# A change to a kernel

A Trainium2 kernel in raw Bass. Each change is traced through the code before it is run; then its result is given, and at the end why.

## The inputs

From the reference program:

~~~python
D_MODEL = 1024
BATCH = 1
SEQ = 512
DEPTH = 1
MIX_WIDTH = D_MODEL
ATTN_WIDTH = D_MODEL // 2
GDN_WIDTH = MIX_WIDTH - ATTN_WIDTH
DIFF_HEAD_DIM = 128
DIFF_QK_DIM = DIFF_HEAD_DIM // 2
DIFF_HEADS = ATTN_WIDTH // DIFF_HEAD_DIM
ATTN_BLOCK = 128
GDN_HEAD_DIM = 128
GDN_HEADS = GDN_WIDTH // GDN_HEAD_DIM
CONV_WIDTH = 4
GDN_CHUNK = 64
IN_COLS = 3 * ATTN_WIDTH + 4 * GDN_WIDTH + 2 * GDN_HEADS
N_KEYS = 128
N_EXPERTS = N_KEYS * N_KEYS
PEER_HEADS = 8
PEER_TOPK = 16
PEER_KEY_DIM = 256
PEER_HALF = PEER_KEY_DIM // 2
PEER_BLOCK = 128
MOD_CHUNKS = 6
NORM_EPS = 1e-6
NEG_INF = -1e30
kernel_name = "hymba_diffattn_gdn_peer_layer"
_drawn_inputs = setup_inputs
def setup_inputs(seed: int = 0) -> dict:
    key = jax.random.key(seed)
    ks = jax.random.split(key, 24)
    D = D_MODEL
    def nrm(k, shape, scale):
        return jax.random.normal(k, shape, jnp.float32) * scale
    dt = jnp.exp(jax.random.uniform(ks[10], (DEPTH, GDN_HEADS), jnp.float32,
                                    minval=math.log(1e-3), maxval=math.log(1e-1)))
    return {
        "x": nrm(ks[0], (BATCH, SEQ, D), 1.0),
        "c": nrm(ks[1], (BATCH, D), 1.0),
        "w_mod": nrm(ks[2], (DEPTH, D, MOD_CHUNKS * D), 0.5 * D ** -0.5),
        "b_mod": nrm(ks[3], (DEPTH, MOD_CHUNKS * D), 0.01),
        "pre_mix_gain": 1.0 + nrm(ks[4], (DEPTH, D), 0.02),
        "post_mix_gain": 1.0 + nrm(ks[5], (DEPTH, D), 0.02),
        "pre_ffn_gain": 1.0 + nrm(ks[6], (DEPTH, D), 0.02),
        "post_ffn_gain": 1.0 + nrm(ks[7], (DEPTH, D), 0.02),
        "w_in": nrm(ks[8], (DEPTH, D, IN_COLS), D ** -0.5),
        "conv_w": nrm(ks[9], (DEPTH, CONV_WIDTH, 3 * GDN_WIDTH), CONV_WIDTH ** -0.5),
        "a_log": jnp.log(jax.random.uniform(ks[11], (DEPTH, GDN_HEADS), jnp.float32,
                                             minval=1.0, maxval=16.0)),
        "dt_bias": dt + jnp.log(-jnp.expm1(-dt)),
        "lambda_q1": nrm(ks[12], (DEPTH, DIFF_QK_DIM), 0.1),
        "lambda_k1": nrm(ks[13], (DEPTH, DIFF_QK_DIM), 0.1),
        "lambda_q2": nrm(ks[14], (DEPTH, DIFF_QK_DIM), 0.1),
        "lambda_k2": nrm(ks[15], (DEPTH, DIFF_QK_DIM), 0.1),
        "attn_norm_gain": 1.0 + nrm(ks[16], (DEPTH, DIFF_HEAD_DIM), 0.02),
        "gdn_norm_gain": 1.0 + nrm(ks[17], (DEPTH, GDN_HEAD_DIM), 0.02),
        "w_out": nrm(ks[18], (DEPTH, MIX_WIDTH, D), MIX_WIDTH ** -0.5),
        "w_query": nrm(ks[19], (DEPTH, D, PEER_HEADS * PEER_KEY_DIM), D ** -0.5),
        "sub_keys": nrm(ks[20], (DEPTH, PEER_HEADS, 2, N_KEYS, PEER_HALF), PEER_HALF ** -0.5),
        "expert_down": nrm(ks[21], (DEPTH, N_EXPERTS, D), D ** -0.5),
        "expert_up": nrm(ks[22], (DEPTH, N_EXPERTS, D), D ** -0.5),
    }
def setup_inputs(seed=0):
    import zlib
    import numpy as np
    out = dict(_drawn_inputs(seed))
    spreads = {}
    factors = {'post_ffn_gain': 8.0, 'lambda_q2': 4.591, 'gdn_norm_gain': 3.018}
    for name, (base, spread) in spreads.items():
        noise = np.random.default_rng([zlib.crc32(name.encode()), seed]).standard_normal(out[name].shape)
        drawn = base * np.exp(spread * noise) if base else spread * noise
        out[name] = __import__('jax').numpy.asarray(drawn.astype(out[name].dtype))
    for name, factor in factors.items():
        out[name] = (out[name] * factor).astype(out[name].dtype)
    return out
~~~

## The kernel

This version passes the check below. Parts that the changes do not touch are left out, as marked.

~~~python
import math
from contextlib import ExitStack
import concourse.bass as bass
from concourse import mybir
F32 = mybir.dt.float32
F32R = mybir.dt.float32r
BF16 = mybir.dt.bfloat16
I32 = mybir.dt.int32
U32 = mybir.dt.uint32
ALU = mybir.AluOpType
ACT = mybir.ActivationFunctionType
AX_X = mybir.AxisListType.X
# ... lines 13 to 16 left out
NB = SEQ // P
H = 4
# ... lines 19 to 22 left out
CJ = 64
# ... lines 24 to 31 left out
T_VA, T_Z, T_KQ, T_GDN, T_OUT, T_QUERY = 0, 4, 8, 16, 28, 36
# ... lines 33 to 58 left out
GDN_ORDER = (4, 5, 6, 7, 0, 1, 2, 3, 8, 9, 10, 11)
# ... lines 60 to 64 left out
def build(nc, x, c, mod_tiles, mod_bias_col, gain_cols, in_tiles,
# ... lines 66 to 71 left out
    with ExitStack() as ctx:
        def sem(name):
            return ctx.enter_context(nc.semaphore(name))
# ... lines 75 to 88 left out
        small = at("small", [P, 64], F32)
# ... lines 90 to 121 left out
        Tm = at("Tm", [P, NB, 512], F32)
        TT = at("TT", [P, NB, 512], F32)
        PM = at("PM", [P, NB, 512], F32)
# ... lines 125 to 150 left out
        LT = at("LT", [P, NB, 512], F32, acts)
        LM = at("LM", [P, NB, 512], F32)
        QKT = at("QKT", [P, NB, 512], F32)
        wT = at("wT", [P, NB, 512], F32)
        egT = at("egT", [P, NB, 512], F32, cursor[0] - NB * 512 * 4)
        carried = vbeta[:, 0, :]
        E = vbeta
        v_copy = {10: state, 11: vnew}
        def out_weights(n):
            if n % 4 >= 2:
                return ((whi_x, wlo_x), (whi_y, wlo_y))[n % 4 - 2]
            return (whi[:, n % SPLIT, :].rearrange("p (a n) -> p a n", a=2),
                    wlo[:, n % SPLIT, :].rearrange("p (a n) -> p a n", a=2))
        def o_hi(k):
            return act_hi[:, k, :] if k < 4 else act_lo[:, k - 4, :]
# ... lines 166 to 171 stand in the diff
            return ap.rearrange("p (h n) -> p h n", h=H)
        conv_w = mrow[:, 0:48].rearrange("p (n j) -> p n j", n=12)
        hgain = mrow[:, 48:50]
        lam_in = mrow[:, 304:560]
        lam = mrow[:, 560:564]
        eps_t = small[:, 0:1]
        ssq = small[:, 4:8]
        rstd = small[:, 8:12]
# ... lines 180 to 189 stand in the diff
        CEXP_STEPS = (2, 3, 5, 6)
        SUMS_AT = 10
        ROW_BANK = (3, 4, 5, 2)
        GRAM_BANK = (6, 0, 3, 4)
        T1_BANK = (5, 2, 3, 4)
        def g16(i):
            return gsm[:, 16 * i:16 * i + 16]
        g_last = gsm[:, 144:160]
        sums = gsm[:, 216:264]
        cum, cum_last, k_sums, q_sums = (gsm[:, 216 + 16 * i:232 + 16 * i] for i in range(4))
        o_ms = gsm[:, 176:208]
# ... lines 201 to 204 left out
        bank = [ctx.enter_context(nc.psum_tensor(f"bank{i}", [P, 512], F32)) for i in range(8)]
# ... lines 206 to 253 left out
        tokcol = small[:, 60:64]
# ... lines 255 to 257 left out
        s_used = sem("split_used")
# ... lines 259 to 301 left out
        s_mx = sem("attn_max")
# ... lines 303 to 305 left out
        s_ptc = sem("attn_transposed_copied")
        s_av = sem("attn_values")
        s_oa = sem("attn_out_copied")
        s_gcol2 = sem("gdn_log_columns")
        s_row = sem("gdn_decay_rows")
        s_du = [sem("gdn_decay_args"), sem("gdn_decay_args_transposed")]
        s_de = sem("gdn_decay_exp")
        s_kg = sem("gdn_grams")
        s_tc = sem("inv_T_transpose_copied")
        s_tm = sem("inv_T_updated")
        s_tr = sem("inv_T_transposed")
        s_t0 = sem("inv_first_T")
# ... lines 318 to 323 stand in the diff
        s_td = sem("inv_T_ready")
        s_uw = sem("gdn_uw")
        s_uwc = sem("gdn_uw_copied")
        s_t1 = sem("inv_first_T_transposed")
        s_qg = sem("q_decayed")
        s_car = sem("scan_state_decayed")
        s_osq = sem("gdn_head_squares")
        s_asq = sem("attn_head_squares_then_roots")
        s_ams = sem("attn_mean_squares_then_inverse_roots")
        s_ona = sem("attn_heads_normed")
        s_wS = sem("scan_wS")
        s_vn = sem("scan_vnew")
# ... lines 336 to 393 left out
        def _(sp):
# ... lines 395 to 422 left out
            for n in range(T_KQ, T_OUT):
                for m in range(4 * n - 16, min(4 * n - 12, 40)):
                    load_mod(m)
                load_raw(n, in_tiles[n if n < T_GDN else T_GDN + GDN_ORDER[n - T_GDN]])
            for n in range(4):
                load_raw(T_OUT + n, out_tiles[n])
# ... lines 429 to 432 left out
            for n in range(4, 8):
                load_raw(T_OUT + n, out_tiles[n])
# ... lines 435 to 449 left out
            def down_tiles(t0, count):
                with sp.Fori(0, count // 4) as i:
                    for j in range(4):
                        t = i * 4 + (t0 + j)
# ... lines 454 to 493 left out
            for b in FINISH:
                for half in range(2):
                    if b == FINISH[-1] or half == 0:
                        sp.wait_ge(s_yo[b], half + 1)
                    if b == FINISH[-1]:
                        w = slice(half * 512, (half + 1) * 512)
                        dq(out[b][:, w], yo[:, b, w]).then_inc(s_out, 16)
                    elif half == 0:
                        dq(out[b], yo[:, b, :]).then_inc(s_out, 16)
            sp.wait_ge(s_out, 16 * (NB + 1))
        @block.gpsimd
        def _(pool):
            g = nc.gpsimd
# ... lines 507 to 512 stand in the diff
                   allow_small_or_imprecise_dtypes=True)
            g.iota(iota16[:], pattern=[[1, TOPK]], base=0, channel_multiplier=0,
                   allow_small_or_imprecise_dtypes=True)
            g.iota(iotaN[:], pattern=[[1, P]], base=0, channel_multiplier=0,
                   allow_small_or_imprecise_dtypes=True)
            g.iota(tokcol, pattern=[[P, NB]], base=0, channel_multiplier=1,
                   allow_small_or_imprecise_dtypes=True)
            g.drain()
            g.affine_select(out=ident[:], in_=ident[:], compare_op=ALU.not_equal, fill=1.0, base=0,
                            pattern=[[-1, P]], channel_multiplier=1).then_inc(s_pool, 1)
            def lo(n, j):
                pool.wait_ge(s_hi, n + 1)
                g.tensor_tensor(wlo[:, j % SPLIT, :], raw[:, j % RAW, :],
                                whi[:, j % SPLIT, :].bitcast(F32), ALU.subtract).then_inc(s_lo, 1)
            def lows(t0, t1):
                with pool.Fori(0, (t1 - t0) // RAW) as i:
                    for j in range(RAW):
                        lo(i * RAW + (t0 + j), t0 + j)
            def by_head(ap):
                return ap.rearrange("p (h n) -> p h n", h=H)
            pool.wait_ge(s_lo, T_KQ)
# ... lines 534 to 539 stand in the diff
                q = qkvT[:, 0:H, t * P:(t + 1) * P]
                last = g.tensor_tensor(q, q, by_head(egT[:, t, :]), ALU.mult)
            last.then_inc(s_qg, 1)
            for n in range(T_OUT, T_OUT + 2):
                lo(n, n)
            pool.wait_ge(s_uw, NB)
            for c in range(NCH - 1):
                pool.wait_ge(s_st, c + 1)
                g.tensor_tensor(by_head(carried), by_head(state[:]),
                                g_last[:, 4 * c:4 * c + 4].unsqueeze(2).to_broadcast([P, H, P]),
                                ALU.mult).then_inc(s_car, 1)
            for n in range(T_OUT + 2, T_QUERY):
                pool.wait_ge(s_hi, n + 1)
                h, l = out_weights(n)
                g.tensor_tensor(l[:], raw[:, n % RAW, :].rearrange("p (a n) -> p a n", a=2),
                                h[:].bitcast(F32), ALU.subtract).then_inc(s_lo, 1)
            lows(T_QUERY, T_DOWN)
            for n in range(T_DOWN, T_DOWN + POOL_DOWN):
                pool.wait_ge(s_hi, n + 1)
                g.tensor_tensor(wlo4[:, n % WSLOT, :], raw[:, n % RAW, :],
                                whi4[:, n % WSLOT, :].bitcast(F32), ALU.subtract).then_inc(s_lo, 1)
# ... lines 561 to 604 left out
        def _(act):
            sc = nc.scalar
            def hi(n):
                raw_wait(act, n)
                if n >= T_DOWN:
                    sc.copy(whi4[:, n % WSLOT, :], raw[:, n % RAW, :]).then_inc(s_hi, 1)
                    return
                if n >= SPLIT:
                    act.wait_ge(s_used, n - SPLIT + 1)
                sc.copy(whi[:, n % SPLIT, :], raw[:, n % RAW, :]).then_inc(s_hi, 1)
# ... lines 615 to 629 left out
            def x_copied(k):
                act.wait_ge(s_xT, k + 1)
                sc.copy(qkvT[:, k, :], bank[k][:]).then_inc(s_xcp, 1)
            def h_made(k):
# ... lines 634 to 643 left out
                sc.copy(act_hi[:, k, :], wk[:, k % 4, :]).then_inc(s_hhi, 1)
# ... lines 645 to 654 left out
            sc.copy(baw_hi[:], baw[:]).then_inc(s_bas, 1)
# ... lines 656 to 664 left out
            def shifted(half, buf):
                for k in range(KD + 1):
# ... lines 667 to 674 left out
                    if k >= 1:
# ... lines 676 to 679 left out
                        sc.copy(act_hi[:, k - 1, :], buf[:, (k - 1) % 4, :]).then_inc(s_hhi, 1)
            hi(T_KQ)
            act.wait_ge(s_used, T_KQ - 1)
            for b in range(NB):
                sc.copy(va[:, b, :], bank[b][:]).then_inc(s_nat, 1)
            hi(T_KQ + 1)
            act.wait_ge(s_used, T_KQ)
            for b in range(NB):
                sc.activation(zs[:, b, :], bank[4 + b][:], ACT.Silu).then_inc(s_nat, 1)
            def kq_copy(n):
                act.wait_ge(s_used, n + 1)
# ... lines 691 to 706 left out
            def exps(i):
                act.wait_ge(s_mx, i + 1)
                n = (i % NB + 1) * P
                for m in range(2):
                    last = sc.activation(pr[:, i % 2, m, 0:n], pr[:, i % 2, m, 0:n], ACT.Exp,
                                         bias=asm[:, i % 2, 2 + m:3 + m],
                                         accum_out=asm[:, i % 2, 4 + m:5 + m])
                last.then_inc(s_ex, 1)
            def copy_t(i):
# ... lines 716 to 719 left out
                sc.copy(pT[:, i % 2, 0:n], bank[6][:, 0:n]).then_inc(s_ptc, 1)
            for s in range(T_OUT - SLOT0):
# ... lines 722 to 725 left out
                if s == H * NB:
                    act.wait_ge(s_used, T_OUT - 1)
                    sc.copy(v_copy[10][:], bank[T_OUT % 2][:]).then_inc(s_vc, 1)
                    act.wait_ge(s_oa, SUMS_AT + 1)
                    sc.activation(k_sums, k_sums, ACT.Ln, bias=eps_t).then_inc(s_l2r, 1)
                    act.wait_ge(s_l2, 1)
                    sc.activation(q_sums, bank[2][:, 0:16], ACT.Ln, bias=eps_t).then_inc(s_l2r, 1)
                if s < H * NB:
                    exps(s)
                if 1 <= s <= H * NB:
                    copy_t(s - 1)
                if s in (10, 14):
                    g = (s - 10) // 4
                    c0 = GDN_ORDER[4 * g]
                    act.wait_ge(s_conv, 4 * g + 4)
                    sc.activation(qkvT[:, c0:c0 + 4, :], qkvT[:, c0:c0 + 4, :],
# ... lines 742 to 747 stand in the diff
            act.wait_ge(s_gcol2, 1)
            sc.activation(g16(G_BEXP), g16(G_B), ACT.Exp)
            sc.activation(g16(G_DEC), g16(G_DEC), ACT.Exp)
            sc.activation(g_last, cum_last, ACT.Exp)
            for t in range(NB):
                act.wait_ge(s_du[0], t + 1)
                sc.activation(E[:, t, :], E[:, t, :], ACT.Exp).then_inc(s_de, 1)
            act.wait_ge(s_used, T_OUT)
            sc.copy(v_copy[11][:], bank[(T_OUT - 1) % 2][:]).then_inc(s_vc, 1)
            def first_t(t):
                act.wait_ge(s_t1, t + 1)
                sc.copy(Tm[:, t, :], bank[T1_BANK[t]][:]).then_inc(s_td, 1)
# ... lines 760 to 767 left out
                last = sc.activation(qkvT[:, 8 + h, :], qkvT[:, 8 + h, :], ACT.Silu)
                if h == H - 1:
                    last.then_inc(s_silu, 1)
            def head_squares(b, g0, junk):
                for g in range(g0, g0 + H):
                    last = sc.activation(junk[:, b, (g % H) * HD:(g % H + 1) * HD],
                                         onat[:, b, g * HD:(g + 1) * HD], ACT.Square,
                                         accum_out=o_ms[:, 8 * b + g:8 * b + g + 1])
                return last
            for n in range(6 * NB):
                t = n % NB
                act.wait_ge(s_pp, n + 1)
# ... lines 780 to 786 stand in the diff
                    first_t(n + 2)
                if n in CEXP_STEPS:
                    c_exps(CEXP_STEPS.index(n))
                if n == VK_STEPS[0]:
                    hi(T_OUT + 1)
                if n in V_STEPS:
                    silu_v(V_STEPS.index(n))
                if n in ASQ_STEPS:
                    b = ASQ_STEPS.index(n)
                    act.wait_ge(s_oa, H * NB)
                    last = head_squares(b, 0, vbeta)
                    if b == NB - 1:
                        last.then_inc(s_asq, 1)
                if n == VK_STEPS[0] + 2:
                    act.wait_ge(s_ams, 1)
                    sc.activation(heads(0), heads(0), ACT.Sqrt).then_inc(s_asq, 1)
                if 2 <= n < 5 * NB + 2:
                    m = n - 2
                    act.wait_ge(s_tr, m + 1)
                    sc.copy(TT[:, m % NB, :], bank[4 + m % 2][:]).then_inc(s_tc, 1)
            for t in range(NB):
# ... lines 808 to 810 left out
                sc.copy(u[:, t, :], bank[2 * (t % 2)][:])
                sc.copy(wT[:, t, :], bank[2 * (t % 2) + 1][:]).then_inc(s_uwc, 1)
            def gate_copy(g):
                act.wait_ge(s_gsp, g + 1)
                for half in range(2):
                    last = sc.copy((gate_m, gate_f)[g][:, half * 512:(half + 1) * 512],
# ... lines 817 to 825 left out
            for c in range(NCH):
                act.wait_ge(s_qkv, c + 1)
                sc.copy(onat[:, c, 512:1024], bank[2 + c % 2][:]).then_inc(s_oc, 1)
# ... lines 829 to 831 left out
                head_squares(c, H, TT).then_inc(s_osq, 1)
# ... lines 833 to 837 left out
            def out_hi(n):
                raw_wait(act, n)
                if n >= T_OUT + 4:
                    act.wait_ge(s_used, n - 3)
                sc.copy(out_weights(n)[0][:], raw[:, n % RAW, :].rearrange("p (a n) -> p a n", a=2)
                        ).then_inc(s_hi, 1)
            out_hi(T_OUT + 2)
            out_hi(T_OUT + 3)
            for k in range(4, KD):
                o_rounded(k)
                if k % 2 == 0:
                    out_hi(T_OUT + 2 + k // 2)
# ... lines 850 to 853 left out
            out_hi(T_OUT + 6)
            out_hi(T_OUT + 7)
# ... lines 856 to 863 left out
            for b in range(NB):
                if b < NB - 1:
                    act.wait_ge(s_yb, b + 1)
                else:
                    act.wait_ge(s_used, T_QUERY)
# ... lines 869 to 882 left out
            def scores_copied(n):
                act.wait_ge(s_qs, n + 1)
                sc.copy(S[:, :, n, :], bank[4 + n % 2][:].rearrange("p (b n) -> p b n", b=NB)
                        ).then_inc(s_S, 1)
            for n in range(16):
                act.wait_ge(s_used, T_QUERY + n + 1)
                if n >= 2:
                    act.wait_ge(s_qs, n - 1)
                sc.copy(qTs[:, n % 2, :], bank[n % 4][:]).then_inc(s_qT, 1)
# ... lines 892 to 897 left out
            def hi_of_down(i, j, t0):
                n = T_DOWN + 3 + t0 + j
                act.wait_ge(s_raw[n % RAW], i * 16 + 16 * (n // RAW + 1))
                sc.copy(whi4[:, n % WSLOT, :], raw[:, n % RAW, :]).then_inc(s_hi, 1)
            def gelu_of(i, j, t0, guarded=True):
                act.wait_ge(s_used, i * 4 + (T_DOWN + t0 + j + 1))
                if guarded:
                    act.wait_ge(s_ast[j % 2], i * 32 + 16 * ((t0 + j) // 2))
                sc.activation(aout[:, j % 2, :], bank[DOWN_BANK[j]][:], ACT.Gelu).then_inc(s_act, 1)
            def down_tiles(t0, count):
                with act.Fori(0, count // 4) as i:
                    for j in range(4):
                        hi_of_down(i, j, t0)
                        gelu_of(i, j, t0)
# ... lines 912 to 929 left out
            def round_coef(t, j):
                act.wait_ge(s_cf, t + 1)
                sc.copy(chi[:, j % WSLOT, :], coef[:, j % WSLOT, :]).then_inc(s_chi, 1)
# ... lines 933 to 937 left out
            def up_ahead(t, i, j, more):
                if more:
                    act.wait_ge(s_used, t + T_UP)
# ... lines 941 to 943 left out
                    sc.copy(whi4[:, n % WSLOT, :], raw[:, n % RAW, :]).then_inc(s_hi, 1)
# ... lines 945 to 948 left out
            def out_square(b, half):
                w = slice(half * 512, (half + 1) * 512)
# ... lines 951 to 965 left out
        def _(pe):
            mm = nc.tensor.matmul
            def split_wait(n):
                pe.wait_ge(s_lo, n + 1)
            def column_tile(slot, out_bank, h_low=None, whi=whi, wlo=wlo, between=None):
                for k in range(KD):
# ... lines 972 to 975 left out
                    w = slice(k * P, (k + 1) * P)
                    mm(out_bank[:], whi[:, slot, w], act_hi[:, k, :], start=(k == 0), stop=False)
                    mm(out_bank[:], whi[:, slot, w], act_lo[:, k, :], start=False, stop=False)
                    last = mm(out_bank[:], wlo[:, slot, w], act_hi[:, k, :], start=False,
                              stop=(k == KD - 1))
                last.then_inc(s_used, 1)
            def natural_tile(slot, q, banks):
                for b in range(NB):
                    for kk in range(2):
                        k = 2 * q + kk
                        w = slice(kk * 512, (kk + 1) * 512)
                        a = slice(b * P, (b + 1) * P)
                        mm(banks[b][:], act_hi[:, k, a], whi[:, slot, w], start=(k == 0), stop=False)
                        mm(banks[b][:], act_hi[:, k, a], wlo[:, slot, w], start=False, stop=False)
                        last = mm(banks[b][:], act_lo[:, k, a], whi[:, slot, w], start=False,
                                  stop=(k == KD - 1))
                last.then_inc(s_used, 1)
            pe.wait_ge(s_pool, 1)
            pe.wait_ge(s_ssq, 1)
            for _ in range(WARM):
                mm(bank[0][:, 0:P], ident[:], ident[:], start=True, stop=True)
# ... lines 997 to 1011 left out
            for k in range(KD):
                mm(bank[2][0:8, :], baw_hi[:, k, :], act_hi[:, k, :], start=(k == 0), stop=False)
                mm(bank[2][0:8, :], baw_hi[:, k, :], act_lo[:, k, :], start=False, stop=False)
                last = mm(bank[2][0:8, :], baw_lo[:, k, :], act_hi[:, k, :], start=False,
# ... lines 1016 to 1025 left out
            def scores(i):
# ... lines 1027 to 1033 left out
                if i >= 2:
                    pe.wait_ge(s_mx, i - 1)
                for m in range(2):
                    r = slice(m * QK, (m + 1) * QK)
                    last = mm(bank[2 + 2 * (i % 2) + m][:, 0:(b + 1) * P], qaT[r, h, b * P:(b + 1) * P],
# ... lines 1039 to 1048 left out
            def values(i):
# ... lines 1050 to 1053 left out
                if i == SUMS_AT:
                    pe.wait_ge(s_sq, 4)
                    mm(bank[7][:, P:P + 16], masks[:, M_U, :], g16(G_LOG), start=True, stop=True)
                    mm(bank[7][:, P + 16:P + 32], ones[:], g16(G_LOG), start=True, stop=True)
                    norm_sums(4, bank[7], P + 32)
                for j in range(b + 1):
                    last = mm(bank[7][:, 0:HD], pT[:, i % 2, j * P:(j + 1) * P],
                              va[:, j, h * HD:(h + 1) * HD], start=(j == 0), stop=(j == b))
                last.then_inc(s_av, 1)
            def norm_sums(c0, to, w0):
                for t in range(NB):
                    for h in range(H):
                        w = w0 + 4 * t + h
                        last = mm(to[:, w:w + 1], l2r[:, c0 + h, t * P:(t + 1) * P], ones[:, 0:1],
                                  start=True, stop=True)
                return last
            def blk(t):
                return slice(t * P, (t + 1) * P)
            def hs(h):
                return slice(h * HD, (h + 1) * HD)
            def rows_of(column, t, to):
                for h in range(H):
                    last = mm(to[:, hs(h)], g16(column)[:, 4 * t + h:4 * t + h + 1].to_broadcast([P, P]),
                              ident[:], start=True, stop=True)
                last.then_inc(s_row, 1)
            def grams():
                for t in range(NB):
# ... lines 1081 to 1084 left out
                    for h in range(H):
                        last = mm(bank[GRAM_BANK[t]][:, hs(h)], qkvT[:, 4 + h, blk(t)], qkvT[:, 4 + h, blk(t)],
                                  start=True, stop=True)
                    last.then_inc(s_kg, 1)
            for s in range(T_OUT - SLOT0):
# ... lines 1090 to 1095 left out
                if n == T_OUT - 1:
                    pe.wait_ge(s_gcol2, 1)
                    pe.wait_ge(s_mx, H * NB)
# ... lines 1099 to 1108 left out
                if s == H * NB:
                    pe.wait_ge(s_sq, 8)
                    pe.wait_ge(s_mx, H * NB - 1)
# ... lines 1112 to 1116 left out
            def first_transposes(t):
                pe.wait_ge(s_t0, t + 1)
                for h in range(H):
                    last = nc.tensor.transpose(bank[T1_BANK[t]][:, hs(h)], TT[:, t, hs(h)], ident[:])
# ... lines 1121 to 1131 left out
            def qk_products(t):
# ... lines 1133 to 1136 left out
                for h in range(H):
                    last = mm(bank[7 - t % 2][:, hs(h)], qkvT[:, 4 + h, blk(t)], qkvT[:, h, blk(t)],
                              start=True, stop=True)
                last.then_inc(s_kg, 1)
            def vk_transposes(t):
                if t == 0:
                    pe.wait_ge(s_silu, 3)
                pe.wait_ge(s_vtd, NB + t)
                for h in range(H):
                    nc.tensor.transpose(bank[6][:, hs(h)], qkvT[:, 8 + h, blk(t)], ident[:])
                for h in range(H):
                    last = nc.tensor.transpose(bank[7][:, hs(h)], qkvT[:, 4 + h, blk(t)], ident[:])
                last.then_inc(s_vt, 1)
            def level_p(n):
                t = n % NB
                pe.wait_ge(s_lm, n + 1)
                if n < NB:
                    pe.wait_ge(s_td, n + 1)
                    if n == 1:
                        pe.wait_ge(s_vc, 2)
                else:
                    pe.wait_ge(s_tm, n - NB + 1)
# ... lines 1159 to 1165 stand in the diff
                pe.wait_ge(s_pc, n + 1)
                if n < NB:
                    pe.wait_ge(s_td, min(n + 2, NB))
                else:
                    pe.wait_ge(s_tc, n - NB + 1)
# ... lines 1171 to 1177 stand in the diff
                t = n % NB
                pe.wait_ge(s_tm, n + 1)
                if n == 0:
                    pe.wait_ge(s_td, NB)
                if n >= 2:
                    pe.wait_ge(s_tc, n - 1)
                for h in range(H):
                    last = nc.tensor.transpose(bank[4 + t % 2][:, hs(h)], Tm[:, t, hs(h)], ident[:])
                last.then_inc(s_tr, 1)
            def join_p(t):
                n = 5 * NB + t
                pe.wait_ge(s_tm, 4 * NB + t + 1)
                pe.wait_ge(s_pc, n - 1)
                for h in range(H):
                    last = mm(bank[t % 2][CJ:P, h * CJ:(h + 1) * CJ], LT[:, t, h * HD + CJ:(h + 1) * HD],
                              Tm[:, t, h * HD:h * HD + CJ], start=True, stop=True)
                last.then_inc(s_pp, 1)
            def join_t(t):
                pe.wait_ge(s_pc, 5 * NB + t + 1)
                pe.wait_ge(s_tc, 4 * NB + t + 1)
                if t < 2:
                    pe.wait_ge(s_tm, 5 * NB + t - 1)
                else:
                    pe.wait_ge(s_td, NB + t - 1)
                for h in range(H):
                    last = mm(bank[2 + t % 2][0:CJ, h * CJ:(h + 1) * CJ], PM[CJ:P, t, h * CJ:(h + 1) * CJ],
                              TT[CJ:P, t, h * HD + CJ:(h + 1) * HD], start=True, stop=True)
                last.then_inc(s_tt, 1)
            for n in range(6 * NB + 1):
# ... lines 1207 to 1222 left out
                if n in VK_STEPS:
                    vk_transposes(VK_STEPS.index(n))
            for t in range(NB):
# ... lines 1226 to 1231 left out
                for h in range(H):
                    mm(bank[2 * (t % 2)][:, hs(h)], TT[:, t, hs(h)], vbeta[:, t, hs(h)], start=True, stop=True)
                for h in range(H):
                    last = mm(bank[2 * (t % 2) + 1][:, hs(h)], kbeg[:, t, hs(h)], TT[:, t, hs(h)],
                              start=True, stop=True)
                last.then_inc(s_uw, 1)
            def gate_row(g):
                for k in range(KD):
                    last = mm(bank[GATE_BANK[g] + k // 4][:, blk(k % 4)],
# ... lines 1241 to 1258 left out
            for c in range(NCH):
                pe.wait_ge(s_st, c + 1)
                for h in range(H):
                    last = mm(bank[0][:, hs(h)], wT[:, c, hs(h)], state[:, hs(h)], start=True, stop=True)
# ... lines 1263 to 1267 left out
                for h in range(H):
                    mm(bank[2 + c % 2][:, hs(h)], qkvT[:, h, blk(c)], state[:, hs(h)], start=(h == 0),
                       stop=False, skip_group_check=True)
                pe.wait_ge(s_vn, c + 1)
                if c < NCH - 1:
                    for h in range(H):
                        last = mm(bank[1][:, hs(h)], kdec[:, c, hs(h)], vnew[:, hs(h)], start=True, stop=True)
                    last.then_inc(s_kv, 1)
                for h in range(H):
                    last = mm(bank[2 + c % 2][:, hs(h)], QKT[:, c, hs(h)], vnew[:, hs(h)],
# ... lines 1278 to 1282 left out
            def out_tile(n):
                split_wait(n)
                pe.wait_ge(s_olo, 2 * (n - T_OUT) + 2)
                h, l = out_weights(n)
                for b in range(NB):
                    if n == T_OUT and b == 2:
                        pe.wait_ge(s_oc, NCH)
                    for kk in range(2):
                        k = 2 * (n - T_OUT) + kk
                        mm(bank[b][:], o_hi(k)[:, blk(b)], h[:, kk, :], start=(k == 0), stop=False)
                        mm(bank[b][:], o_hi(k)[:, blk(b)], l[:, kk, :], start=False, stop=False)
                        last = mm(bank[b][:], o_lo(k)[:, blk(b)], h[:, kk, :], start=False, stop=(k == KD - 1))
                last.then_inc(s_used, 1)
            for n in range(T_OUT, T_OUT + 2):
                out_tile(n)
                for k in range(2 * (n - T_OUT) + 4, 2 * (n - T_OUT) + 6):
                    head_transposes(k)
            for n in range(T_OUT + 2, T_OUT + 4):
                out_tile(n)
            for b in range(NB):
                for q in range(4):
                    n = T_OUT + 4 + q
# ... lines 1305 to 1307 left out
                    for kk in range(2):
                        k = 2 * q + kk
                        o = bank[4 + b][:]
                        mm(o, o_hi(k)[:, blk(b)], h[:, kk, :], start=(k == 0), stop=False)
                        mm(o, o_hi(k)[:, blk(b)], l[:, kk, :], start=False, stop=False)
                        last = mm(o, o_lo(k)[:, blk(b)], h[:, kk, :], start=False, stop=(k == KD - 1))
                    if b == NB - 1:
                        last.then_inc(s_used, 1)
# ... lines 1316 to 1328 left out
            def key_scores(n):
# ... lines 1330 to 1334 left out
                for b in range(NB):
                    last = mm(bank[4 + n % 2][:, blk(b)], qTs[:, n % 2, blk(b)], keys[:, n, :],
# ... lines 1337 to 1365 left out
            def up_half(j, b, half, start, stop):
                a = blk(b)
                w = slice(half * 512, (half + 1) * 512)
                o = bank[2 * b + half][:]
                mm(o, chi[:, j % WSLOT, a], whi4[:, j % WSLOT, w], start=start, stop=False,
                   skip_group_check=True)
                mm(o, chi[:, j % WSLOT, a], wlo4[:, j % WSLOT, w], start=False, stop=False,
                   skip_group_check=True)
                return mm(o, clo[:, j % WSLOT, a], whi4[:, j % WSLOT, w], start=False, stop=stop,
                          skip_group_check=True)
            def up_tile(t, j, start):
# ... lines 1377 to 1383 left out
                last.then_inc(s_used, 1)
# ... lines 1385 to 1400 left out
        def _(dve):
            v = nc.vector
            tt, ts, stt = v.tensor_tensor, v.tensor_scalar, v.scalar_tensor_tensor
# ... lines 1404 to 1413 left out
            for k in range(6):
                ts(xk[:, k * P:(k + 1) * P], xo, k, None, ALU.logical_shift_right)
            v.drain()
            ts(masks[:, M_FIRST, :], xk[:, 0:P], 1, None, ALU.is_equal)
            ts(masks[:, MT:MT + 6, :], xk[:, 0:6 * P].rearrange("p (k n) -> p k n", k=6), 1, None,
               ALU.is_equal)
            v.drain()
            tt(masks[:, MT:MT + 6, :], masks[:, MT:MT + 6, :],
               lt.unsqueeze(1).to_broadcast([P, 6, P]), ALU.mult)
            tt(masks[:, M_FIRST, :], masks[:, M_FIRST, :], lt, ALU.mult)
            ts(masks[:, M_NOT_AFTER, :], lt, -1.0, -NEG, ALU.add, ALU.mult)
            ts(masks[:, M_NOT_U, :], masks[:, M_U, :], -1.0, -NEG, ALU.add, ALU.mult)
            ts(negm[:], rel[:], 0.0, NEG, ALU.is_lt, ALU.mult).then_inc(s_xij, 1)
# ... lines 1427 to 1434 left out
            def mod_columns(half, k0, k1):
                v.drain()
                w = slice(k0, k1)
# ... lines 1438 to 1447 left out
            def low(half, k, buf):
                dve.wait_ge(s_hhi, KD * half + k + 1)
                tt(act_lo[:, k, :], buf[:, k % 4, :], act_hi[:, k, :].bitcast(F32),
                   ALU.subtract).then_inc(s_hlo, 1)
            def weight_low(n):
                dve.wait_ge(s_hi, n + 1)
                tt(wlo[:, n % SPLIT, :], raw[:, n % RAW, :], whi[:, n % SPLIT, :].bitcast(F32),
                   ALU.subtract).then_inc(s_lo, 1)
# ... lines 1456 to 1461 left out
            for q in range(4):
                for m in range(4 * q, 4 * q + 4):
                    mod_tile(m)
                    if m == 0:
# ... lines 1466 to 1468 left out
                        for b in range(2, NB):
                            last = ts(xn[:, b, :], xn[:, b, :], rstd[:, b:b + 1], None, ALU.mult)
# ... lines 1471 to 1482 left out
            tt(baw_lo[:], baw[:], baw_hi[:].bitcast(F32), ALU.subtract).then_inc(s_bas, 1)
# ... lines 1484 to 1486 left out
            def conv_part(n, ps, j):
                c = GDN_ORDER[n]
                o = qkvT[:, c, :]
                if j == 3:
                    return ts(o, ps, conv_w[:, c, 3:4], None, ALU.mult)
# ... lines 1492 to 1495 left out
            def conv(n):
                dve.wait_ge(s_used, T_GDN + n + 1)
# ... lines 1498 to 1506 left out
            ts(hgain[:, 0:1], hgain[:, 0:1], 1.0 - LAMBDA_INIT, None, ALU.mult)
# ... lines 1508 to 1512 left out
            tt(lam[:, 2:3], lam[:, 0:1], lam[:, 1:2], ALU.subtract)
            v.drain()
            ts(lam[:, 2:3], lam[:, 2:3], LAMBDA_INIT, -1.0, ALU.add, ALU.mult)
# ... lines 1516 to 1525 left out
            ts(g16(G_BETA), g16(G_BETA), 1.0, None, ALU.add)
            ts(g16(G_LNB), g16(G_LNB), -1.0, LOG_FLOOR, ALU.mult, ALU.max)
# ... lines 1528 to 1532 left out
            def biased(i):
                h, b = divmod(i, NB)
                n = (b + 1) * P
                if b == 0:
                    stt(out=bias[:, h % 2, :], in0=rel[:], scalar=-(2.0 ** (-8.0 * (h + 1) / H)),
                        in1=negm[:], op0=ALU.mult, op1=ALU.add)
                    v.drain()
                dve.wait_ge(s_sc, i + 1)
                if i >= 2:
                    dve.wait_ge(s_pt, i - 1)
                for m in range(2):
                    v.tensor_tensor_reduce(out=pr[:, i % 2, m, 0:n], in0=bank[2 + 2 * (i % 2) + m][:, 0:n],
# ... lines 1545 to 1551 stand in the diff
                a = asm[:, i % 2, 4:6]
                v.reciprocal(a, a)
                v.drain()
                tt(a[:, 1:2], a[:, 1:2], lam[:, 2:3], ALU.mult)
                ts(pr[:, i % 2, 0, 0:n], pr[:, i % 2, 0, 0:n], a[:, 0:1], None, ALU.mult)
                v.drain()
                stt(out=pr[:, i % 2, 0, 0:n], in0=pr[:, i % 2, 1, 0:n], scalar=a[:, 1:2],
                    in1=pr[:, i % 2, 0, 0:n], op0=ALU.mult, op1=ALU.add).then_inc(s_pd, 1)
            def attn_out(i):
                h, b = divmod(i, NB)
                dve.wait_ge(s_av, i + 1)
# ... lines 1563 to 1566 left out
            def k_columns():
# ... lines 1568 to 1572 left out
                tt(g16(G_DEC), cum_last, g16(G_A), ALU.subtract).then_inc(s_gcol2, 1)
            def q_column():
# ... lines 1575 to 1577 left out
                ts(g16(G_C), g16(G_C), math.log(HD ** -0.5), None, ALU.add).then_inc(s_gcol2, 1)
            def decay_args(out, t, row_bank, mask):
                for h in range(H):
                    w = slice(h * HD, (h + 1) * HD)
                    last = stt(out=out[:, t, w], in0=bank[row_bank][:, w],
                               scalar=g16(G_A)[:, 4 * t + h:4 * t + h + 1], in1=masks[:, mask, :],
                               op0=ALU.subtract, op1=ALU.add)
                return last
            v.drain()
            for s in range(T_OUT - SLOT0):
# ... lines 1588 to 1595 left out
                if EARLY + 2 * s == 38:
                    mod_columns(1, 0, KD)
                if T_GDN <= SLOT0 + s < T_OUT - 2:
                    conv(SLOT0 + s - T_GDN)
                if s < H * NB:
                    difference(s)
            for t in range(NB):
                dve.wait_ge(s_row, t + 1)
                decay_args(E, t, ROW_BANK[t], M_NOT_AFTER).then_inc(s_du[0], 1)
            attn_out(H * NB - 1)
            q_column()
# ... lines 1607 to 1613 stand in the diff
                tt(by_head(TT[:, t, :]), ident[:].unsqueeze(1).to_broadcast([P, H, P]),
                   by_head(TT[:, t, :]), ALU.subtract).then_inc(s_t0, 1)
            def c_args(t):
                dve.wait_ge(s_row, NB + t + 1)
                decay_args(QKT, t, 7 - t % 2, M_NOT_U).then_inc(s_du[1], 1)
            def decayed_qk(t):
                dve.wait_ge(s_ce, t + 1)
                dve.wait_ge(s_kg, NB + t + 1)
# ... lines 1622 to 1629 stand in the diff
                for t in pair:
                    level_factors(t)
                v.drain()
                for t in pair:
                    first_level(t)
# ... lines 1635 to 1644 stand in the diff
                tt(by_head(vbeta[:, t, :]), by_head(bank[6][:]), bc(g16(G_BETA), t), ALU.mult)
                tt(by_head(kbeg[:, t, :]), by_head(bank[7][:]), bc(g16(G_BEXP), t), ALU.mult)
                tt(by_head(kdec[:, t, :]), by_head(bank[7][:]), bc(g16(G_DEC), t),
                   ALU.mult).then_inc(s_vtd, 1)
# ... lines 1649 to 1655 stand in the diff
                   bank[2 + t % 2][0:CJ, 0:H * CJ].rearrange("p (h n) -> p h n", h=H), -1.0, None,
                   ALU.mult).then_inc(s_td, 1)
            for n in range(5 * NB):
                updated(n)
                if n + 1 in CROW_STEPS:
                    c_args(CROW_STEPS.index(n + 1) + 1)
                for m, steps in CONV_STEPS.items():
                    if n in steps:
                        if n == steps[0]:
                            dve.wait_ge(s_vc, m - 9)
                        last = conv_part(m, v_copy[m][:], 3 - steps.index(n))
# ... lines 1667 to 1673 left out
                if n in VK_STEPS:
                    if n == VK_STEPS[0]:
                        dve.wait_ge(s_asq, 1)
                        ts(heads(0), heads(0), 1.0 / HD, EPS, ALU.mult, ALU.add).then_inc(s_ams, 1)
                    scaled_vk(VK_STEPS.index(n))
                if n == VK_STEPS[3]:
                    dve.wait_ge(s_asq, 2)
                    v.reciprocal(heads(0), heads(0))
                if n + NB < 5 * NB:
                    v.drain()
                    masked(n + NB)
            for t in range(NB):
                joined(t)
            for b in range(NB):
                o = by_head(onat[:, b, 0:512])
                tt(o, o, o_ms[:, 8 * b:8 * b + 4].unsqueeze(2).to_broadcast([P, H, P]),
                   ALU.mult).then_inc(s_ona, 1)
            def mean_squares(t):
                dve.wait_ge(s_osq, t + 1)
                rows = o_ms[:, 8 * t + 4:8 * t + 8]
                ts(rows, rows, 1.0 / HD, EPS, ALU.mult, ALU.add).then_inc(s_oms, 1)
# ... lines 1695 to 1698 left out
            def normed_heads(t):
# ... lines 1700 to 1704 left out
                tt(by_head(o), by_head(o), rows.unsqueeze(2).to_broadcast([P, H, P]),
                   ALU.mult).then_inc(s_on, 1)
            def o_remainder(k):
                dve.wait_ge(s_ohi, k + 1)
                stt(out=o_lo(k), in0=bank[6 + k % 2][:], scalar=hgain[:, k // 4:k // 4 + 1],
                    in1=o_hi(k).bitcast(F32), op0=ALU.mult, op1=ALU.subtract).then_inc(s_olo, 1)
            dve.wait_ge(s_uwc, NB)
            for c in range(NCH):
                dve.wait_ge(s_wS, c + 1)
                tt(vnew[:], u[:, c, :], bank[0][:], ALU.subtract).then_inc(s_vn, 1)
# ... lines 1715 to 1734 left out
            def block_mean(b):
# ... lines 1736 to 1738 left out
                ts(rstd[:, b:b + 1], rstd[:, b:b + 1], 1.0 / D, EPS, ALU.mult, ALU.add).then_inc(s_ym, 1)
# ... lines 1740 to 1743 left out
            def y_by_gate(b, half):
                w = slice(half * 512, (half + 1) * 512)
                tt(xs2[:, b, w], bank[4 * half + b][:], gate_m[:, w], ALU.mult)
            def x1_mean(b):
                dve.wait_ge(s_ssq, 3 + b)
                ts(rx[:, b:b + 1], ssq[:, b:b + 1], 1.0 / D, EPS, ALU.mult, ALU.add).then_inc(s_msq, 1)
# ... lines 1750 to 1769 left out
            ts(xs2[:, NB - 1, :], xn[:, NB - 1, :], rx[:, NB - 1:NB], None, ALU.mult).then_inc(s_xs1, 1)
            for k in range(0, KD, 2):
# ... lines 1772 to 1774 left out
                ts(hfl2[:, (k + 1) % 4, :], bank[4 + (k + 1) % 4][:], acol[:, 1, k + 1:k + 2], bcol[:, 1, k + 1:k + 2],
# ... lines 1776 to 1779 left out
            def splits(count):
                for _ in range(count):
# ... lines 1782 to 1785 left out
                    tt(wlo4[:, n % WSLOT, :], raw[:, n % RAW, :], whi4[:, n % WSLOT, :].bitcast(F32),
                       ALU.subtract).then_inc(s_lo, 1)
                    split[0] += 1
            def top16(lists, between):
# ... lines 1790 to 1800 left out
                first, second = slice(0, 8), slice(8, 16)
# ... lines 1802 to 1821 left out
            def sparse_picks():
                ts(idx_row[:], esp[:], float(N_TILES * P), None, ALU.add)
                ts(idx_act[:], esp[:], float(SEQ), tokcol[:, NG:NB], ALU.mult, ALU.add)
                v.tensor_copy(gsp[:], pick[:, 2, :]).then_inc(s_idx, 1)
            def merge(b):
# ... lines 1827 to 1830 left out
                ts(cell[:], esp[:], float(TD), tokcol[:, b:b + 1], ALU.mult, ALU.add)
                ts(spare[:], iotaN[:], float(P), tokcol[:, b:b + 1], ALU.mult, ALU.add)
                v.drain()
                v.tensor_copy(first_f[:], first_u[:])
                stt(out=spare[:], in0=spare[:], scalar=float(CELLS + b * P * (PICKS - 1)), in1=cell[:],
                    op0=ALU.add, op1=ALU.subtract)
# ... lines 1837 to 1882 left out
            def retrieve(b):
# ... lines 1884 to 1893 left out
                tt(best[:], best[:], gsum[:, 0:PH].unsqueeze(2).to_broadcast([P, PH, TOPK]),
                   ALU.subtract).then_inc(s_best, 1)
                flat = match[:].rearrange("p h k a -> p (h k) a")
                for m, (op, arg) in enumerate([(ALU.logical_shift_right, 4), (ALU.bitwise_and, 15)]):
                    ts(posi[:], pos[:], arg, None, op)
# ... lines 1899 to 1941 left out
            def clo_of(t):
                dve.wait_ge(s_chi, t + 1)
                tt(clo[:, t % WSLOT, :], coef[:, t % WSLOT, :], chi[:, t % WSLOT, :].bitcast(F32),
                   ALU.subtract).then_inc(s_clo, 1)
            def add_row(k):
                q = k // APICK
                if k % APICK == 0:
                    w = slice(k, k + APICK)
# ... lines 1950 to 1954 left out
                if k == 0:
                    ts(ysp[:], rows[:, 0, :], c, None, ALU.mult).then_inc(s_axpy, 1)
# ... lines 1957 to 1979 left out
            def finish(n):
                b = FINISH[n]
                def by_gate(half):
                    w = slice(half * 512, (half + 1) * 512)
# ... lines 1984 to 1989 left out
                ts(rstd[:, b:b + 1], rstd[:, b:b + 1], 1.0 / D, EPS, ALU.mult, ALU.add).then_inc(s_ym, 1)
# ... lines 1991 to 1994 left out
                for half in range(2):
                    w = slice(half * 512, (half + 1) * 512)
# ... lines 1997 to 2055 left out
~~~

## The check

Each version is built for the chip and then run in the instruction-level simulator with its race detector on. The run must end, and the outputs must be finite and agree with the reference within bounds. A version can fail by a data race, a semaphore race, a deadlock, NaN or inf, wrong values, a read of memory that it has not written, or a refusal by the build. The simulator fills memory that was never written with NaN and refuses most reads of bytes that still belong to an earlier tile.

## Change 1, to the kernel above

~~~diff
--- before.py
+++ after.py
@@ -166,6 +166,12 @@
         def o_lo(k):
             return act_hi[:, k + 4, :] if k < 4 else act_lo[:, k, :]
         M_NOT_AFTER, M_NOT_U, M_U, M_FIRST, MT = 0, 1, 2, 3, 4
+        def half_of(h):
+            return slice(h * CJ, (h + 1) * CJ)
+        def first_runs(ap, n):
+            return ap.rearrange("p (g z c) -> p g z c", z=2, c=2 << n // NB)[:, :, 0, :]
+        def by_run(ap, n):
+            return ap.rearrange("p (g c) -> p g c", c=2 << n // NB)
         def mask4(m):
             return masks[:, m, :].unsqueeze(1).to_broadcast([P, H, P])
         def by_head(ap):
@@ -180,10 +186,11 @@
         ssq2 = small[:, 32:40]
         asm = small[:, 40:52].rearrange("p (s v) -> p s v", s=2)
         rx = small[:, 56:60]
+        none2 = small[:, 52:54]
         G_BETA, G_Y, G_AY, G_SP, G_LNB, G_A, G_DEC, G_BEXP, G_LOG = range(9)
         G_C, G_B = G_Y, G_AY
         QK_STEPS = (6, 7, 8, 9)
-        VK_STEPS = (10, 12, 14, 16)
+        VK_STEPS = (11, 13, 15, 17)
         V_STEPS = (6, 7, 8, 9)
         CONV_STEPS = {10: (2, 3, 4, 5), 11: (5, 6, 7, 8)}
         CROW_STEPS = (1, 4, 5)
@@ -318,6 +325,7 @@
         s_vt = sem("gdn_vk_transposed")
         s_vtd = sem("gdn_qk_and_vk_scaled")
         s_lm = sem("inv_masked")
+        s_lt = sem("inv_L_ready")
         s_pp = sem("inv_P")
         s_pc = sem("inv_P_copied")
         s_tt = sem("inv_update")
@@ -507,6 +515,7 @@
             g.memset(ident[:], 0.0)
             g.memset(ones[:], 1.0)
             g.memset(small[:, 0:1], EPS)
+            g.memset(none2, 0.0)
             g.iota(xij[:, 0, :], pattern=[[0, P]], base=0, channel_multiplier=1)
             g.iota(xij[:, 1, :], pattern=[[1, P]], base=0, channel_multiplier=0)
             g.iota(rel[:], pattern=[[-1, 512]], base=384, channel_multiplier=1,
@@ -534,6 +543,11 @@
             lows(T_KQ, T_OUT)
             pool.wait_ge(s_sc, H * NB)
             g.memset(zeros[:], 0.0).then_inc(s_zm, 1)
+            pool.wait_ge(s_used, T_OUT)
+            for t in range(NB):
+                pool.wait_ge(s_lt, t + 1)
+                g.tensor_tensor(by_head(LM[:, t, :]), by_head(LT[:, t, :]), mask4(MT + 1), ALU.mult
+                                ).then_inc(s_lm, 1)
             pool.wait_ge(s_kg, 2 * NB)
             pool.wait_ge(s_ce, NB)
             for t in range(NB):
@@ -742,6 +756,9 @@
                                   ACT.Silu).then_inc(s_silu, 1)
                     if g == 0:
                         act.wait_ge(s_modu, 40)
+                if s in (11, 14):
+                    g = (s - 11) // 3
+                    c0 = GDN_ORDER[4 * g]
                     act.wait_ge(s_silu, g + 1)
                     for n in range(c0, c0 + 4):
                         sc.activation(l2r[:, n, :], qkvT[:, n, :], ACT.Square).then_inc(s_sq, 1)
@@ -780,7 +797,7 @@
                 if n >= NB:
                     act.wait_ge(s_tt, n - NB + 1)
                 if n < 5 * NB:
-                    sc.copy(PM[:, t, :], bank[t % 2][:]).then_inc(s_pc, 1)
+                    sc.copy(PM[:, t, 0:H * CJ], bank[t % 2][:, 0:H * CJ]).then_inc(s_pc, 1)
                 else:
                     sc.copy(PM[CJ:P, t, 0:H * CJ], bank[t % 2][CJ:P, 0:H * CJ]).then_inc(s_pc, 1)
                 if n < 2:
@@ -1159,7 +1176,8 @@
                 if n >= 2:
                     pe.wait_ge(s_pc, n - 1)
                 for h in range(H):
-                    last = mm(bank[t % 2][:, hs(h)], LM[:, t, hs(h)], Tm[:, t, hs(h)], start=True, stop=True)
+                    last = mm(by_run(bank[t % 2][:, half_of(h)], n), LM[:, t, hs(h)],
+                              first_runs(Tm[:, t, hs(h)], n), start=True, stop=True)
                 last.then_inc(s_pp, 1)
             def level_t(n):
                 k, t = divmod(n, NB)
@@ -1171,7 +1189,7 @@
                 if n >= 2:
                     pe.wait_ge(s_tm, n - 1)
                 for h in range(H):
-                    last = mm(bank[2 + t % 2][:, hs(h)], TT[:, t, hs(h)], PM[:, t, hs(h)],
+                    last = mm(bank[2 + t % 2][:, half_of(h)], TT[:, t, hs(h)], PM[:, t, half_of(h)],
                               start=True, stop=True)
                 last.then_inc(s_tt, 1)
             def t_transposes(n):
@@ -1545,7 +1563,7 @@
                                            in1=bias[:, h % 2, 512 - n:512], scale=1.0, scalar=-3e38,
                                            op0=ALU.add, op1=ALU.max, accum_out=asm[:, i % 2, m:m + 1])
                 v.drain()
-                ts(asm[:, i % 2, 2:4], asm[:, i % 2, 0:2], -1.0, None, ALU.mult).then_inc(s_mx, 1)
+                tt(asm[:, i % 2, 2:4], none2, asm[:, i % 2, 0:2], ALU.subtract).then_inc(s_mx, 1)
             def difference(i):
                 n = (i % NB + 1) * P
                 dve.wait_ge(s_ex, i + 1)
@@ -1607,7 +1625,7 @@
             def level_factors(t):
                 dve.wait_ge(s_kg, t + 1)
                 dve.wait_ge(s_de, t + 1)
-                tt(LT[:, t, :], E[:, t, :], bank[GRAM_BANK[t]][:], ALU.mult)
+                tt(LT[:, t, :], E[:, t, :], bank[GRAM_BANK[t]][:], ALU.mult).then_inc(s_lt, 1)
             def first_level(t):
                 tt(by_head(TT[:, t, :]), by_head(LT[:, t, :]), mask4(M_FIRST), ALU.mult)
             def first_inverse(t):
@@ -1622,8 +1640,7 @@
                 tt(QKT[:, t, :], QKT[:, t, :], bank[7 - t % 2][:], ALU.mult).then_inc(s_vtd, 1)
             def masked(n):
                 k, t = divmod(n, NB)
-                if k >= 1:
-                    dve.wait_ge(s_pp, n - NB + 1)
+                dve.wait_ge(s_pp, n - NB + 1)
                 tt(by_head(LM[:, t, :]), by_head(LT[:, t, :]), mask4(MT + 1 + k), ALU.mult).then_inc(s_lm, 1)
             for t0 in (0, 2):
                 pair = (t0, t0 + 1)
@@ -1635,10 +1652,6 @@
                 v.drain()
                 for t in pair:
                     first_inverse(t)
-                if t0 == 0:
-                    dve.wait_ge(s_used, T_OUT)
-                for t in pair:
-                    masked(t)
             c_args(0)
             def scaled_vk(t):
                 dve.wait_ge(s_vt, t + 1)
@@ -1649,7 +1662,8 @@
             def updated(n):
                 k, t = divmod(n, NB)
                 dve.wait_ge(s_tt, n + 1)
-                tt(Tm[:, t, :], Tm[:, t, :], bank[2 + t % 2][:], ALU.subtract).then_inc(s_tm, 1)
+                new = first_runs(Tm[:, t, :], n)
+                tt(new, new, by_run(bank[2 + t % 2][:, 0:H * CJ], n), ALU.subtract).then_inc(s_tm, 1)
             def joined(t):
                 dve.wait_ge(s_tt, 5 * NB + t + 1)
                 ts(by_head(TT[0:CJ, t, :])[:, :, CJ:HD],
~~~

### Trace

1. Hunks in order.
   - Helpers `half_of`, `first_runs`, `by_run`: 64-column slices and runs of c = 2 << (n // NB).
   - `none2 = small[:, 52:54]`; `VK_STEPS` moves from (10, 12, 14, 16) to (11, 13, 15, 17).
   - New semaphore `s_lt`; GpSimd memset of `none2`.
   - GpSimd waits `s_used`, then `s_lt`, writes the first four `LM` blocks and increments `s_lm`.
   - ScalarE squares go from s in (10, 14) to s in (11, 14).
   - `PM` copy, `level_p` and `level_t` shrink to 256 columns of banks 0-1 and 2-3.
   - The negated maximum becomes `none2 - max`.
   - `level_factors` increments `s_lt`; `masked` always waits `s_pp`; the DVE calls `masked(0..3)` and their `s_used` wait go.
   - `updated` changes only the first runs of `Tm`.

2. Shapes. At n = 0, c is 2. `first_runs` on 128 columns gives [128, 32, 2], and `by_run` on 64 bank columns gives [128, 32, 2]. At n = 10, c = 8 gives [128, 8, 8] twice. At n = 19, c = 32 gives [128, 2, 32] twice. In `updated`, 512 columns of `Tm` and 256 of the bank give [128, 128, 2] at n = 0. Head h takes columns 64h to 64h+63 on both sides, so the heads line up. Each output fits one bank.

3. Are the dropped columns really zero? The mask `MT + 1 + k` keeps pairs with xor in [2^(k+1), 2^(k+2)), one triangle only. So LM-transposed has rows in the second half of each 2c block and columns in the first half. Multiplying by the block-diagonal `Tm` keeps nonzero columns in the first halves only, and so does the product with T. The subtraction leaves the second-half columns alone, as the full product would. This closes.

4. Does anything still read the unwritten halves? `level_t` reads `PM[:, t, half_of(h)]`, columns 0 to 255, which the copy fills. `updated` reads `[:, 0:H * CJ]`. The join already used `PM[CJ:P, t, 0:H * CJ]`. `t_transposes` reads all of `Tm`, which `first_t` fills. No unwritten read.

5. `none2`. `asm` ends at column 52, `rx` begins at 56 and `tokcol` at 60, so 52 and 53 are free among printed names. The memset precedes `g.drain()` and the `s_pool` increment. DVE's opening wait is left out. Both inputs are [P, 2] in SBUF at partition 0, and the `v.drain()` before the subtraction stays. 0 - x equals the old -x.

6. Squares at s = 11. `values(10)` waits `s_sq` 4. ScalarE at s = 11 runs `exps(11)`, `copy_t(10)`, then squares after `s_silu` 1, which was posted at s = 10. These need `scores(11)` and the transposes of 10, neither of which depends on `values(10)` in a printed line. The PE placement is left out; no printed cycle appears. For g = 1 both silu and squares are at s = 14 and the silu block stands first.

7. `VK_STEPS`. DVE at n = 11 waits `s_asq` 1 and posts `s_ams`; ScalarE waits for it at n = 13. DVE's n = 11 needs `s_tt` 12, ahead of anything gated by that ScalarE step. The last step, 17, is below 5 * NB = 20, so all four run. No cycle seen.

8. The removed `dve.wait_ge(s_used, T_OUT)` also stood ahead of `c_args(0)`. `QKT` follows `LT`, which sits at the address `acts`, so is its write still held back from the last column tile's reads? `c_args(0)` waits `s_row` 5. That fifth row set needs the column from `q_column`, after `attn_out(15)`. The Trainium skill's TensorE page says matmuls complete in program order, so the wait covers the tile if the row set is issued after it; that placement is left out. No finding.

9. GpSimd's `LM` writes. It reads `LT` after `s_lt` t+1, in SBUF, with a broadcast mask DVE made long before. `s_used` T_OUT protects the bytes of `LM`. The later DVE write of the same block waits `s_pp` n-3, so block t is overwritten only after `level_p(t)` has read it. Per block the data order holds provided PE read the block GpSimd wrote.

10. Does `s_lm` identify that block? Before, DVE alone incremented it, so a count of n+1 meant blocks 0..n. Now GpSimd gives four increments and DVE the next sixteen, while `level_p(n)` still does `pe.wait_ge(s_lm, n + 1)`. What holds DVE's first increment, from `masked(4)`, until GpSimd's fourth?

11. `masked(4)` runs after `updated(0)`, which waits `s_tt` 1, and after `s_pp` 1. `c_args(1)` in between waits `s_row` 6. `level_t(0)` waits `s_pc` 1 and `s_td` 2, and `level_p(0)` waits `s_lm` 1. None of these asks for GpSimd's blocks 2 or 3. DVE has issued `level_factors(3)`, but that only lets GpSimd begin block 3.

12. Could PE order supply the edge? If `level_t(0)` came after `level_p(3)`, `s_tt` 1 would imply `s_lm` had reached 4. The loop body is left out, but `for n in range(6 * NB + 1)` has 25 trips for 24 P steps and 24 update steps, which suggests a lag of one: `level_t(0)` on trip 1, `level_p(3)` on trip 3. The bank waits fit: `level_t(0)` asks `s_td` 2 because bank 2 is `T1_BANK[1]`, not for all four.

13. So with GpSimd finished through block 2, `s_lm` is 3. DVE's `masked(4)` makes it 4, and `level_p(3)`, waiting for 4, may read `LM[:, 3, :]` before GpSimd has written it. In likely timing GpSimd is ahead, since a long chain through ScalarE and PE precedes `updated(0)`; the values would then be right. But the wait for 4 can be met by either engine's increment and no printed line orders the two.

14. Other shared counters for contrast: `s_td` is raised by ScalarE four times, then by DVE in `joined`, which waits on `s_tt` 5 * NB + t + 1, far downstream of all four. `s_lm` has no such edge.

15. Ranking. The arithmetic, shapes and reduced copies close. The unordered handover of `s_lm` from GpSimd to DVE is the first fault expected: a semaphore race that a race detector reports even if the timing is lucky. A data race on `LM[:, 3, :]` would be its consequence. The remaining doubt is the unprinted PE loop. The forecast is a semaphore race.

Verdict before the run: it fails with a semaphore race (chance of passing: 24 in 100).

### Result

The version failed with a semaphore race.

~~~text
SemaphoreRace: DVE (I-8037) increments semaphore 178:inv_masked from 4 to 5 and is not ordered after PE (I-5395)'s wait for it >= 3, which can be met by Pool (I-794) (incremented it to 3) and also by this update: on hardware the wait may pass after either.
~~~

## Trying a fix

Steps 10 to 13 found this. The message's 4 to 5 is DVE's first increment, `masked(4)`; >= 3 is PE's wait in `level_p(2)`; Pool's third increment meets it. DVE needs an edge after Pool's fourth, supplied at its first `LM` write.

~~~diff
--- before.py
+++ after.py
@@ -1641,4 +1641,6 @@
             def masked(n):
                 k, t = divmod(n, NB)
+                if n == NB:
+                    dve.wait_ge(s_lm, NB)
                 dve.wait_ge(s_pp, n - NB + 1)
                 tt(by_head(LM[:, t, :]), by_head(LT[:, t, :]), mask4(MT + 1 + k), ALU.mult).then_inc(s_lm, 1)
~~~

Before DVE's first increment only GpSimd raises `s_lm`, so a wait for 4 orders all sixteen DVE increments after all four of GpSimd's, and hence after those counted by PE's early waits. GpSimd needs `s_used` T_OUT and four `s_lt`, all due before `masked(4)`, so no cycle appears. The remaining risk is a hidden fault around the removed `s_used` wait or the left-out PE loop. Chance of passing: 83 in 100.

The patched version passed the check.

The run confirms that the wait at `n == NB` removes the reported race without a deadlock; the patched version was not run on a chip. It cures the fault, since the handover now has a real edge. It gives up overlap: DVE's `masked(4)`, which rewrites only block 0, waits for GpSimd's block 3 too. A counter for GpSimd's four blocks alone would keep that overlap. That the removed `s_used` wait and the left-out PE loop are harmless rests on this run alone.

## Why change 1 failed

Rule: an increment that a wait for at least a count did not count is safe when it is ordered after that wait, or after the increments that the wait counted. Ordered after neither, it races if the wait can also be met by it in place of a counted one, as here, where every increment is 1. In the original kernel DVE alone raised `s_lm`, in block order, so its own program order supplied the second condition.

A chip could be harmed: for these blocks PE is held only by a count, so if GpSimd is late enough, PE can multiply a block of `LM` that GpSimd has not yet written. How often GpSimd would be late was not run.

The trace in hindsight. The forecast was right.

Step 10 decided it, by asking what holds DVE's first increment behind GpSimd's; step 11 listed waits before `masked(4)` and found none that supplies the edge. Step 13 worked the case of `level_p(3)`, while the message names the wait one block earlier; the same missing edge leaves both open.

Step 12's lag of one rested on the left-out PE loop body. The message bears out what it was used for: `level_t(0)` does not stand behind all of the first four P steps. Steps 6 and 8 also left placements open, and step 8 took the address of `QKT` from the left-out `at`.

The patched version keeps the narrowed products, `none2`, the moved steps and GpSimd's share of the masking, so the checks of these hold in the simulator.

To carry over. When part of a counted sequence moves to another engine but keeps its semaphore, check that the second engine's first increment is ordered after every wait meant for the first engine's counts, or after the increments those waits count; otherwise the count no longer says whose block is ready.
